# A change to a kernel

A Trainium2 kernel in raw Bass. Each change is traced through the code before it is run; then its result is given, and at the end why.

## The inputs

From the reference program:

~~~python
D_MODEL = 1024
BATCH = 1
SEQ = 512
DEPTH = 2
POOL_GROUPS = 4
POOL_GROUP_DIM = 64
POOL_WINDOWS = (2, 4, 8, 16)
D_POOL = POOL_GROUPS * POOL_GROUP_DIM
D_CONV = 256
CONV_WIDTH = 31
N_HEADS = 8
N_KV_HEADS = 2
HEAD_DIM = 64
D_ATTN = N_HEADS * HEAD_DIM
D_KV = N_KV_HEADS * HEAD_DIM
IDX_HEADS = 8
IDX_DIM = 64
TOPK_MAX = 256
Q_BLOCK = 128
ROPE_THETA = 10000.0
N_BRANCH = 3
IN_SIZES = (D_POOL, 2 * D_CONV, D_ATTN, D_KV, D_KV, IDX_HEADS * IDX_DIM, IDX_DIM, IDX_HEADS, N_BRANCH * D_MODEL)
D_IN = sum(IN_SIZES)
D_FF = 2816
FFN_CONV_WIDTH = 3
LN_EPS = 1e-5
DEEPNORM_ALPHA = (2 * DEPTH) ** 0.25
DEEPNORM_BETA = (8 * DEPTH) ** -0.25
GRID_W = 64
CTX_LEN = 256
N_EVEN = (DEPTH + 1) // 2
N_ODD = DEPTH // 2
EPS = 1e-6
RWKV_HEAD = 64
RWKV_HEADS = (3 * D_MODEL // 4) // RWKV_HEAD
RWKV_W = RWKV_HEADS * RWKV_HEAD
LORA_W = 64
LORA_A = 64
FOUR_GROUPS = 4
FOUR_W = D_MODEL - RWKV_W
FOUR_GROUP_W = FOUR_W // FOUR_GROUPS
MIX_W = RWKV_W + FOUR_W
RWKV_GN_EPS = 64e-5
def setup_inputs(seed=0):
    out = dict(first_inputs(seed))
    for name, value in second_inputs(seed + 1).items():
        if name != "x":
            out[name + "_2"] = value
    return out
def setup_inputs(seed=0):
    import zlib
    import numpy as np
    out = dict(_drawn_inputs(seed))
    spreads = {}
    factors = {'b_in': 4.073,
     'conv_dw_b': 5.036,
     'conv_ln_g': 8.0,
     'conv_ln_b': 8.0,
     'ffn_dw_b': 4.527,
     'ev_w2_2': 5.599,
     'ev_lnx_b_2': 4.477}
    for name, (base, spread) in spreads.items():
        noise = np.random.default_rng([zlib.crc32(name.encode()), seed]).standard_normal(out[name].shape)
        drawn = base * np.exp(spread * noise) if base else spread * noise
        out[name] = __import__('jax').numpy.asarray(drawn.astype(out[name].dtype))
    for name, factor in factors.items():
        out[name] = (out[name] * factor).astype(out[name].dtype)
    return out
~~~

## The kernel

This version passes the check below. Parts that the changes do not touch are left out, as marked.

~~~python
import math
from contextlib import ExitStack, contextmanager
import numpy as np
import concourse.bass as bass
from concourse import mybir
F32 = mybir.dt.float32
F32R = mybir.dt.float32r
I32 = mybir.dt.int32
ALU = mybir.AluOpType
ACT = mybir.ActivationFunctionType
AX_X = mybir.AxisListType.X
P = 128
D = 1024
KD = D // P
L = 512
DEPTH = 2
POOL_WINDOWS = (2, 4, 8, 16)
POOL_TAIL = max(POOL_WINDOWS)
D_CONV = 256
TAPS = 31
HEADS, HEAD_DIM = 8, 64
# ... lines 22 to 27 left out
CTX = 256
T2 = CTX + L
GRID_W = 64
RW_HEADS = 12
RW_PAIRS = RW_HEADS // 2
RWKV_W = RW_HEADS * 64
N_SHIFT = 3 * RWKV_W + 256
CH = 64
NCH = T2 // CH
# ... lines 37 to 126 left out
    sems, held, turn = [], None, 0
# ... lines 128 to 131 left out
def stage(nc, names, ahead=None):
    ctx = ExitStack()
    Used.turn = 1 - Used.turn
    sems = []
    if ahead:
        sems += ahead.sems
        ctx.push(ahead.held)
    sems += [ctx.enter_context(nc.semaphore(f"{n}_{Used.turn}")) for n in names.split()]
    with nc.Block() as block:
        if Used.sems:
            @block.gpsimd
            def _(pool):
                clear(pool, Used.sems)
        yield block, sems
    if Used.held:
        Used.held.close()
    Used.sems, Used.held = sems, ctx
# ... lines 149 to 154 left out
    Used.sems, Used.held = [], None
# ... lines 156 to 181 left out
        last = nc.tensor.matmul(out[32 * j:32 * j + 32, :], mean_w[:, 0:32], x[:, n * j:n * j + n], start=start, stop=stop)
    return last
def to_all_rows(nc, banks, strips, pick):
    for j in range(4):
        ps = slice(32 * j, 32 * j + 32)
        last = nc.tensor.matmul(banks[:, j, 0:strips.shape[1]], pick[ps, :], strips[ps, :], start=True, stop=True)
# ... lines 188 to 190 left out
def four_banks(psum, first):
    return psum[:, 512 * first:512 * first + 2048].rearrange("p (j n) -> p j n", j=4)
class Deviation:
    NAMES = "dev_summed dev_safe dev_root dev_inverted dev_spread "
    COUNT = 5
# ... lines 196 to 215 left out
def norm_stats(nc, x, sq, room, psum, common, eps, ahead):
# ... lines 217 to 220 left out
    with stage(nc, "strips_ready strips_taken mean_ready centered squared hi_made " + Deviation.NAMES) as (block, sems):
# ... lines 222 to 257 left out
class NormEnd:
    NAMES = "norm_scaled norm_shifted norm_rounded norm_rested "
    COUNT = 4
# ... lines 261 to 290 left out
class Ring:
    def __init__(self, nc, ctx, name, landing, width, split=2):
        sb = lambda what, n, dt: ctx.enter_context(nc.sbuf_tensor(f"{name}_{what}", [P, n, width], dt))
# ... lines 294 to 306 left out
        self.sems = [self.held.enter_context(nc.semaphore(f"ahead{Ahead.turn}_landed{i}")) for i in range(ring.landing)]
# ... lines 308 to 319 left out
class Products:
    def __init__(self, nc, sems, ring, loads, groups, psum, regions, raw_tiles=(), both=(), ahead=None, pieces=1, need=None):
# ... lines 322 to 328 left out
        for i, parts in enumerate(loads):
# ... lines 330 to 332 left out
        self.last_of = {g[0]: i for i, g in enumerate(groups)}
        self.split_tiles = [t for t in range(len(loads)) if t not in raw_tiles]
        self.split_at = {t: i for i, t in enumerate(self.split_tiles)}
        self.whole = set(raw_tiles) | set(both)
        self.first = min(ring.split, len(self.split_tiles))
        self.sent, self.made = (n, ahead.split) if ahead else (0, 0)
        self.pieces = 1 if self.made else pieces
        self.finals = [i for i, x in enumerate(groups) if x[2]]
        self.region_at = [sum(x[2] is not None for x in groups[:i]) for i in range(len(groups))]
# ... lines 342 to 355 left out
    def load(self, sp, start=0, stop=None):
        n = self.ring.landing
        for i in range(max(start, self.sent), len(self.loads) if stop is None else stop):
# ... lines 359 to 388 left out
    def wait_lo(self, engine, i):
        if i < self.made:
            return
        if i < self.first:
            engine.wait_ge(self.first_lo_done, self.count(i))
        else:
            engine.wait_ge(self.lo_done, i - self.first + 1)
# ... lines 396 to 403 left out
    def split_first(self, dve):
        for i in range(self.made, self.first):
            self.make_lo(dve, self.nc.vector, i, self.first_lo_done)
    def split_lo(self, pool):
        for i in range(self.first, len(self.split_tiles)):
# ... lines 409 to 426 left out
        last = self.issue(pe, g, products, 0, raw, hi, lo, by_piece)
# ... lines 428 to 438 left out
        last = self.issue(pe, g, products[a:b], a, None, self.ring.hi[i], self.ring.lo[i], False)
        if part == parts - 1:
            last.then_inc(self.ready, 1)
    def issue(self, pe, g, products, first, raw, hi, lo, by_piece):
        for i, issue in enumerate(products, first):
# ... lines 444 to 449 left out
def block_of(at, k, n, left=0, width=None):
    def place(slot):
        view = slot[:, at:at + k * n].rearrange("p (k n) -> p k n", k=k)
        return view if width is None else view[:, :, left:left + width]
# ... lines 454 to 456 left out
class Modulation:
    NAMES = "rows_ready rows_taken mod_turned mod_taken "
    COUNT = 4
# ... lines 460 to 475 left out
    def make(self, pe, i):
# ... lines 477 to 480 left out
        for k in range(KD):
            strip = slice(32 * (k % STRIPS), 32 * (k % STRIPS) + 32)
# ... lines 483 to 501 left out
def ffn(nc, ring, loads, groups, n_up, thirds, psum, u, cv, hidden, h, col, kept_norm, next_norm, ahead, norm_of, next_tiles, mod_of, mod_after, silu, silu_dram):
    names = Products.names(ring, ahead) + NormEnd.NAMES + "step convolved activated multiplied rounded parted silu_landed "
    with stage(nc, names + Modulation.landing(1) + Modulation.NAMES, ahead) as (block, sems):
# ... lines 505 to 508 left out
        s.first = s.made + 1
        norm = norm_of(s.more[:NormEnd.COUNT])
        step, convolved, activated, multiplied, rounded, parted, silu_landed = s.more[NormEnd.COUNT:NormEnd.COUNT + 7]
        mod = mod_of(s.more[NormEnd.COUNT + 8:], s.more[NormEnd.COUNT + 7:NormEnd.COUNT + 8], 6, 7)
        mod_at = {g: i for i, g in enumerate(mod_after)}
# ... lines 514 to 607 left out
def between(nc, pool_in, pool_w, pw, pool_y, conv, o, sq, column, psum, common, col, parts, ahead):
    mean, mean_w = psum[:, 0:L], common["mean_conv"]
    pooled_at = lambda c: psum[:, (2 + c) * 512:(3 + c) * 512]
    names = ("pool_w_landed pooled pool_scaled mean_ready centered squared scaled silu_done "
             "o_rounded pool_rounded conv_rounded weights_hi " + Deviation.NAMES)
    V, S = nc.vector, nc.scalar
    rest = lambda c, x: V.tensor_tensor(parts[1][:, c, :], x, parts[0][:, c, :].bitcast(F32), ALU.subtract)
    with stage(nc, names) as (block, sems):
# ... lines 616 to 626 left out
        def _(pe):
# ... lines 628 to 631 left out
            for c in range(2):
                for half in range(2):
                    ps = slice(64 * half, 64 * half + 64)
                    last = nc.tensor.matmul(pooled_at(c)[ps, :], pool_w[ps, c, :], pool_in[ps, c, :], start=True, stop=True)
# ... lines 636 to 688 left out
def merge_and_out(nc, ring, loads, groups, n_merge, psum, gates, early, y3, merged, wo_parts, h, ahead, next_tiles):
    with stage(nc, Products.names(ring, ahead) + "step opened merged rounded rested", ahead) as (block, sems):
# ... lines 691 to 753 left out
def attention(nc, l, q, kd, qi, ki, v, wi, o, psum, common, ring, loads, groups, evacuate, ahead):
    ident = common["ident"]
    with ExitStack() as ctx:
        sb = lambda name, shape: ctx.enter_context(nc.sbuf_tensor(f"{name}{l}", shape, F32))
# ... lines 758 to 773 left out
        with stage(nc, Products.names(ring, ahead) + names, ahead) as (block, sems):
# ... lines 775 to 780 left out
            half_of = lambda h: slice(64 * (h % 2), 64 * (h % 2) + 64)
# ... lines 782 to 788 left out
            def _(pe):
                def scores(b, h):
                    n, ps = b * HEADS + h, half_of(h)
                    if n >= 2:
                        pe.wait_ge(scores_taken, n - 1)
                    nc.tensor.matmul(score_bank(n, (b + 1) * P), q[ps, h // 2, b * P:(b + 1) * P],
                                     kd[ps, h // 4, 0:(b + 1) * P], start=True, stop=True).then_inc(scores_ready, 1)
                def logits(b, i):
                    n, h = (b - 1) * HEADS + i, i ^ 1
                    ps = half_of(h)
                    if n >= 2:
                        pe.wait_ge(logits_taken, n - 1)
                    nc.tensor.matmul(logit_bank(n, (b + 1) * P), qi[ps, h // 2, b * P:(b + 1) * P],
                                     ki[ps, 0:(b + 1) * P], start=True, stop=True).then_inc(logits_ready, 1)
# ... lines 803 to 938 left out
def dense(nc, offset, n_k, moving, step=256, columns=None, start=True, stop=True):
    def product(k, i, which, part):
        def issue(raw, hi, lo, region):
            at = offset + k * step
            to = region[:, columns[0]:columns[1]] if columns else region
            return nc.tensor.matmul(to, (hi, lo)[which][:, at:at + P], moving(k)[part],
                                    start=start and k == 0 and i == 0, stop=stop and k == n_k - 1 and i == 2)
        return issue
    return [product(k, i, which, part) for k in range(n_k) for i, (which, part) in enumerate(((0, 0), (0, 1), (1, 0)))]
# ... lines 948 to 967 left out
def begin(nc, w, table, common, psum, h, norm_columns, mod, places, dram, ahead):
    V, S, PE = nc.vector, nc.scalar, nc.tensor
# ... lines 970 to 974 left out
    with ExitStack() as ctx:
        sb = lambda name, shape, dt=F32: ctx.enter_context(nc.sbuf_tensor("start_" + name, shape, dt))
# ... lines 977 to 990 left out
        with stage(nc, names + Deviation.NAMES + Modulation.landing(tiles) + Modulation.NAMES) as (block, sems):
# ... lines 992 to 1031 left out
            def _(pe):
                def turn_chunk(i, tokens, c):
                    if i >= 4:
                        pe.wait_ge(chunk_taken, i - 3)
                    for b in range(tokens.shape[1]):
                        last = PE.transpose(chunk_bank(i, L)[:, b * P:(b + 1) * P], tokens[:, b, c * P:(c + 1) * P], ident)
# ... lines 1038 to 1040 left out
                for i in range(2):
                    last = PE.transpose(psum[:, 3 * 512 + i * P:3 * 512 + (i + 1) * P], rows[:, i, :], ident)
# ... lines 1043 to 1069 left out
            def _(act):
# ... lines 1071 to 1077 left out
                for i, name in enumerate(("c", "c_ctx")):
                    S.activation(silu_c[:, :, i], columns[:, at[name]:at[name] + KD], ACT.Silu).then_inc(silu_ready, 1)
                for i, name in enumerate(("ln_in_g", "ln_in_b")):
# ... lines 1081 to 1151 left out
def first_block_layer(nc, ctx, l, w, h, gates, rstd, parts, common, psum, rope_dram, columns, last_norm, mod, mod_tiles, silu_dram, ring,
# ... lines 1153 to 1182 left out
    with ctx:
        sb = lambda name, shape: ctx.enter_context(nc.sbuf_tensor(f"{name}{l}", shape, F32))
# ... lines 1185 to 1194 left out
        with ExitStack() as inner:
# ... lines 1196 to 1210 left out
            def index_keys():
                def product(k, i, which, part):
                    return lambda raw, hi, lo, region: nc.tensor.matmul(
                        region[0:KI_WI, :], (hi, lo)[which][:, k * KI_WI:(k + 1) * KI_WI], moving(k)[part],
                        start=k == 0 and i == 0, stop=k == KD - 1 and i == 2)
                return [product(k, i, which, part) for k in range(KD) for i, (which, part) in enumerate(((0, 0), (0, 1), (1, 0)))]
            groups = [(g, index_keys() if kind == "ki" else dense(nc, 0, KD, moving, step=P), "act") for g, (kind, _) in enumerate(what)]
# ... lines 1218 to 1220 left out
            for g, (kind, i) in enumerate(what):
# ... lines 1222 to 1225 left out
            turns_of = lambda g: [n for n, turn in enumerate(turns) if turn[0] == g]
            done_at = {w_: g for g, w_ in enumerate(what)}
            keys_copied, index_copied = done_at["qi", 1], done_at["qi", 3]
            def evacuate(g, region):
                kind, i = what[g]
                if kind in home:
                    to = home[kind](i)
                    rows_ = slice(0, to.shape[0])
# ... lines 1234 to 1242 left out
            names = (Products.names(ring, tiles) + "rows_zeroed rows_landed rope_landed columns_turned columns_ready turned turn_taken "
                     "copies_landed step " + NormEnd.NAMES)
            with stage(nc, names, tiles) as (block, sems):
                s = Products(nc, sems, ring, loads, groups, psum, [(512 * b, 512) for b in ((0, 5, 1, 2, 3, 4) if l else range(6))], ahead=tiles)
                s.first = s.made + 1
# ... lines 1248 to 1310 left out
                def _(dve):
# ... lines 1312 to 1354 left out
                    for i in range(2):
                        dve.wait_ge(s.by_act, s.evacuated(done_at[("pool", i)], "act"))
                        a, b = sums[:, 0, :], sums[:, 1, :]
                        for half in range(2):
                            ps = slice(64 * half, 64 * half + 64)
                            src, shift, which = pool_in[ps, i, :], 1, 0
                            win = POOL_WINDOWS[2 * i + half]
                            while shift < win:
                                dst = sums[ps, which, :]
                                chain.then(nc.vector.tensor_tensor(dst[:, shift:], src[:, shift:], src[:, 0:L - shift], ALU.add))
                                chain.then(nc.vector.tensor_copy(dst[:, 0:shift], src[:, 0:shift]))
                                src, which, shift = dst, 1 - which, 2 * shift
                            cut = common["pool_cut"][ps, i * POOL_TAIL:(i + 1) * POOL_TAIL]
                            x = pool_in[ps, i, :]
                            other = sums[ps, which, 0:POOL_TAIL]
                            chain.then(nc.vector.tensor_tensor(other, src[:, 0:POOL_TAIL], cut, ALU.mult))
                            chain.then(nc.vector.scalar_tensor_tensor(x[:, POOL_TAIL:], src[:, POOL_TAIL:], 1.0 / win,
                                                                      x[:, POOL_TAIL:], ALU.mult, ALU.subtract))
                            chain.then(nc.vector.tensor_tensor(x[:, 0:POOL_TAIL], other, x[:, 0:POOL_TAIL], ALU.subtract))
# ... lines 1374 to 1384 left out
        with ExitStack() as inner:
# ... lines 1386 to 1393 left out
            loads = [[(block_of(P * at_, n, P), outs[j][:, :, P * m:P * m + P]) for j, (at_, n) in enumerate(merging)] for m in range(KD)]
# ... lines 1395 to 1407 left out
    with ExitStack() as inner:
# ... lines 1409 to 1420 left out
        groups += [(n_up + 3 * m + i, dense(nc, 0, b - a, of_third(a), step=P, start=a == 0, stop=b == KF), "dve" if b == KF else None)
                   for m in range(KD) for i, (a, b) in enumerate(thirds)]
# ... lines 1423 to 1430 left out
SPLIT = ((0, CTX), (CTX, T2))
LEVELS = (2, 4, 8, 16, 32)
def wide(psum, i):
    return psum[:, i * 1024 + 1024 - T2:(i + 1) * 1024]
def even_sums(nc, last_norm, mod, coef, room, sq, kept, kept_dram, h, xc, xc_dram, mus, stats, strips, at, psum, common, ahead):
# ... lines 1436 to 1438 left out
    n, m = L // 4, T2 // 4
    sums, mean = psum[:, 0:n], four_banks(psum, 1)[:, :, 0:n]
    means, roots, next_roots, spare = strips[:, 0:n], strips[:, n:2 * n], strips[:, 2 * n:2 * n + m], cols(strips, 2 * n + m)
    names = ("kept_landed context_landed strips_ready strips_taken mean_ready centered old_squared scaled squared context_squared hi_made biased "
             + Deviation.NAMES + Deviation.NAMES.replace("dev_", "next_"))
    with stage(nc, names) as (block, sems):
# ... lines 1445 to 1447 left out
        after = Deviation(nc, sems[17:], psum, 0, 4, common["strips"], next_roots, EPS2)
# ... lines 1449 to 1532 left out
def even_products(nc, w, u_dram, gates_dram, hn, gated, lora, w2, masks, parts, ring, loads, tables, raw, stats, mus, h, xc,
                  psum, common, coef, k_k, inv_norms, ahead):
    V, S, PE = nc.vector, nc.scalar, nc.tensor
# ... lines 1536 to 1538 left out
    spans = ((0, slice(CTX, T2), h), (1, slice(0, CTX), xc))
    groups = [(i, over_chunks(nc, 0, range(KD), parts, SPLIT, P), "act") for i in range(30)]
# ... lines 1541 to 1543 left out
    with stage(nc, Products.names(ring, ahead) + names, ahead) as (block, sems):
        s = Products(nc, sems, ring, loads, groups, psum, [(1024 * r + 1024 - T2, T2) for r in range(3)], ahead=ahead)
        s.first = s.made + 1
        (scaled, shifted, rounded, rest_dve, rest_pool, step, mixed, tables_landed, late_landed, by_channel, z_taken, by_token,
         gate_done, spilled, squared, norms_summed, norms_out, roots_out, *stored) = s.more
        norms = psum[:, 6 * 512:6 * 512 + T2 // 4]
# ... lines 1550 to 1555 left out
        def _(sp):
# ... lines 1557 to 1564 left out
            sp.dma_start(w2[:, 0, :], w["ev_w2_2"][0].rearrange("d k n -> (d k) n")).then_inc(late_landed, 16)
            sp.dma_start(w2[:, 1, :], w["ev_a2_2"][0].rearrange("d k n -> (d k) n")).then_inc(late_landed, 16)
# ... lines 1567 to 1575 left out
        def _(pe):
            first_two(pe, s, KD, 3, lambda c: pe.wait_ge(rest_pool if c % 2 else rest_dve, c // 2 + 1))
            for g in range(2, len(groups)):
                s.multiply(pe, g)
                for i in channel_items(g):
# ... lines 1581 to 1586 left out
                    PE.matmul(channel_bank(i), gated[:, 6 + j, t * P:(t + 1) * P], ch, start=True, stop=True).then_inc(by_channel, 1)
                if g in token_after:
# ... lines 1589 to 1592 left out
                    for table, t0, nt, a, b in ((ctx_table, 0, 2, 0, CTX), (seq_table, 2, 4, CTX, T2)):
                        for part in range(2):
                            for t in range(nt):
                                last = PE.matmul(token_out[:, a:b], z[:, j, t0 + t, part * P:(part + 1) * P], table[:, part, t, :],
# ... lines 1597 to 1606 left out
        def _(act):
# ... lines 1608 to 1618 left out
            for g in range(len(groups)):
# ... lines 1620 to 1646 left out
                if m == 20:
                    act.wait_ge(mixed, 20)
                    S.activation(lora[:, 0, :], lora[:, 0, :], ACT.Tanh)
# ... lines 1650 to 1658 left out
        def _(dve):
# ... lines 1660 to 1668 left out
            for m in range(20):
# ... lines 1670 to 1674 left out
                x, y = raw[:, m % 2, :], u[:, m % 4, :] if m < 18 else lora[:, m - 18, :]
# ... lines 1676 to 1681 left out
                for i, (dst, src, j) in enumerate(pairs):
# ... lines 1683 to 1697 left out
def even_layer(nc, w, h, last_norm, mod, xc, xc_dram, kept, kept_dram, common, psum, columns, at, coef):
    col = lambda name, i=0: cols(columns, at[name] + i)
    spill = lambda name, chunks, tokens=T2: nc.dram_tensor(name + "_spill", [P, chunks, tokens], F32, kind="Internal").ap()
    gates_dram, u_dram, o_dram = spill("gates", 8), spill("mixed", 18), spill("recurrence", RW_PAIRS)
    with ExitStack() as ctx:
        sb = lambda name, *shape: ctx.enter_context(nc.sbuf_tensor("second_" + name, [P, *shape], F32))
        m0, m1 = CONST_AT["upper"][0], CONST_AT["dft_ch"][0]
        masks, w2, lora, inv_norms = sb("masks", m1 - m0), sb("w2", 2, RWKV_W), sb("lora", 2, T2), sb("inv_norms", T2 // 4)
        with ExitStack() as inner:
            sbi = lambda name, *shape: inner.enter_context(nc.sbuf_tensor("second_" + name, [P, *shape], F32))
            hn, gated = sbi("mixed_in", KD, T2)[:, :, :], sbi("gated", 10, T2)[:, :, :]
            tables = sbi("dft_channels", 2 * P)[:, :], sbi("dft_seq", 2, 4, L)[:, :, :, :], sbi("dft_ctx", 2, 2, CTX)[:, :, :, :]
            parts = [inner.enter_context(nc.sbuf_tensor(n, [P, KD, T2], F32R))[:, :, :] for n in ("hn_hi", "hn_lo")]
            ring = Ring(nc, inner, "even", 3, KD * P)
            raw, mus = sbi("raw", 2, T2)[:, :, :], sbi("mus", 7, 20)[:, :, :]
# ... lines 1713 to 1717 left out
            even_products(nc, w, u_dram, gates_dram, hn, gated, lora[:, :, :], w2[:, :, :], masks[:, :], parts, ring, loads, tables, raw,
                          stats, mus, h, xc, psum, common, coef, lambda c: col("k_k", c), inv_norms[:, :], ahead)
        rwkv(nc, w, u_dram, o_dram, common, psum, col, at, columns, masks, w2, lora, inv_norms)
    return o_dram, gates_dram
def halves_matmul(nc, out, lhsT, rhs, start=True, stop=True, crossed=False):
    for hf in range(2):
        ps, to = slice(64 * hf, 64 * hf + 64), 1 - hf if crossed else hf
        last = nc.tensor.matmul(out[64 * to:64 * to + 64, :], lhsT[ps, :], rhs[ps, :], start=start, stop=stop)
# ... lines 1726 to 1729 left out
class Steps:
    NAMES = "p_ready p_taken u_ready u_taken s_ready state_ready state_scaled y_summed s_begun out_ready o_added "
    COUNT = 11
# ... lines 1733 to 1754 left out
        last = halves_matmul(nc, self.y_of(k), self.u_sb, b.mats[:, slot_of(self.i, n), CH:2 * CH], start=True, stop=False)
# ... lines 1756 to 1760 left out
        last = halves_matmul(self.nc, self.y_of(k), self.v(k), self.buf.ntrk[:, slot_of(self.i, self.order[k]), CH:],
                             start=False, stop=True, crossed=True)
# ... lines 1763 to 1825 left out
class Operands:
    def __init__(self, sb):
# ... lines 1828 to 1830 left out
        self.v_tok = sb("v_tok", 2, NCH, CH)
        self.put, self.st = sb("put", 3, CH), sb("st", 2, CH)
        self.o, self.decay = sb("o", 2, T2), sb("decay", 3, NCH)
SLOTS = 2 * NCH
GROUPS = NCH // 4
def slot_of(i, j):
    return (NCH * i + j) % SLOTS
def chunk_order(d):
    n = CTX // CH
    return list(range(NCH)) if d == 0 else list(range(n - 1, -1, -1)) + list(range(NCH - 1, n - 1, -1))
def rwkv(nc, w, u_dram, o_dram, common, psum, col, at, columns, masks, w2, lora, inv_norms):
    passes = 2 * RW_PAIRS
    with ExitStack() as ctx:
        sb = lambda name, *shape: ctx.enter_context(nc.sbuf_tensor("second_" + name, [P, *shape], F32))
        m0 = CONST_AT["upper"][0]
        mask = lambda name: masks[:, CONST_AT[name][0] - m0:sum(CONST_AT[name]) - m0]
        rkv = sb("rkv", 3, T2)
# ... lines 1848 to 1853 stand in the diff
        NORM_LOADS = 16 * (4 + 4 - SPLIT[1][0] // (T2 // 4) + 1)
        V, S, PE, G = nc.vector, nc.scalar, nc.tensor, nc.gpsimd
        by_chunk = lambda x: x.rearrange("p (n t) -> p n t", t=CH)
        r, k0, v = rkv[:, 0, :], rkv[:, 1, :], rkv[:, 2, :]
        triple = lambda p: u_dram[:, 0:18, :].rearrange("p (s c) t -> p s c t", s=3)[:, :, p, :]
        eye = mask("eye64")
# ... lines 1860 to 1865 stand in the diff
                     "rising exps_ready k_ready bonus_in bonus_ready step rkv_landed stored ")
            COUNT = 14
            PHASES = 12
            def __init__(self, sems, i, stores=None):
                (self.w_projected, self.a_projected, self.sg_ready, self.a_ready,
                 self.norm_ready, self.sums_ready, self.rising, self.exps_ready, self.k_ready,
                 self.bonus_in, self.bonus_ready, self.step, self.rkv_landed, self.stored) = sems
                self.p, self.d = divmod(i, 2)
                self.phases = self.PHASES if i < passes else 0
                self.region = wide(psum, 2)
                self.k = k_forward if self.d == 0 else sg
                self.loads = self.d == 0 and self.p < RW_PAIRS
                self.stores = stores
                ar, bk = buf.ar[:, i % 3, :, :], buf.bk[:, i % 2, :, :]
                self.a_op, self.r_op, self.b_op, self.k_op = ar[:, :, 0:CH], ar[:, :, CH:], bk[:, :, 0:CH], bk[:, :, CH:]
                self.decay = buf.decay[:, i % 3, :]
                self.n_sums = 1 if self.d == 0 else 2
            def load(self, sp):
                if self.loads:
                    sp.dma_start(rkv[:, :, :], triple(self.p)).then_inc(self.rkv_landed, 16)
                if self.stores is not None:
                    sp.dma_start(o_dram[:, self.stores, :], buf.o[:, self.stores % 2, :]).then_inc(self.stored, 16)
# ... lines 1888 to 1899 stand in the diff
                        pe.wait_ge(norms_landed, NORM_LOADS)
                    for j, (lo_, hi_) in enumerate(SPLIT):
                        ps = slice(32 * j, 32 * j + 32)
                        last = PE.matmul(self.region[:, lo_:hi_], pick_rows[ps, p * P:(p + 1) * P], norm_rows[ps, lo_:hi_], start=True, stop=True)
                    last.then_inc(self.norm_ready, 1)
                if phase == 5 and d == 1:
                    pe.wait_ge(self.a_ready, 1)
                    pe.wait_ge(self.bonus_in, 1)
                    project(self.region, common["head_sum"], cum[:, :]).then_inc(self.bonus_ready, 1)
            def act(self, act, phase):
                p, d = self.p, self.d
                if phase == 0:
                    act.wait_ge(self.w_projected, 1)
                    S.activation(sg[:, :], self.region, ACT.Sigmoid, bias=col("w0", 6 * d + p)).then_inc(self.sg_ready, 1)
                if phase == 1:
                    act.wait_ge(self.a_projected, 1)
                    S.activation(a[:, :], self.region, ACT.Sigmoid, bias=col("a0", 6 * d + p)).then_inc(self.a_ready, 1)
# ... lines 1917 to 1959 left out
                    V.tensor_tensor(o, self.region, v, ALU.mult)
                if phase == 9:
                    dve.wait_ge(self.exps_ready, 2)
                    V.scalar_tensor_tensor(self.a_op, by_chunk(kk[:, :]), -1.0, by_chunk(e2[:, :]), ALU.mult, ALU.mult)
                if phase == 10:
                    chain.then(V.tensor_tensor(a[:, :], kk[:, :], a[:, :], ALU.mult))
                if phase == 11:
                    V.tensor_tensor(self.b_op, by_chunk(a[:, :]), by_chunk(e3[:, :]), ALU.mult)
            def pool(self, pool, phase):
                if phase == 6:
                    if self.loads:
                        pool.wait_ge(self.rkv_landed, 16)
                    pool.wait_ge(self.exps_ready, 1)
                    G.tensor_tensor(self.r_op, by_chunk(r), by_chunk(e1[:, :]), ALU.mult)
                if phase == 8:
                    pool.wait_ge(self.k_ready, 1)
                    G.tensor_tensor(self.k_op, by_chunk(self.k[:, :]), by_chunk(e3[:, :]), ALU.mult)
            def due(self, place, places):
                return range(self.phases * place // places, self.phases * (place + 1) // places)
        def first_terms():
            with stage(nc, Terms.NAMES + "norms_landed") as (block, sems):
                terms, norms_landed = Terms(sems[:Terms.COUNT], 0), sems[Terms.COUNT]
                @block.sync
                def _(sp):
                    terms.load(sp)
                    for j in range(4):
                        n = T2 // 4
                        sp.dma_start(norm_rows[0:32, n * j:n * j + n], inv_norms[32 * j:32 * j + 32, :]).then_inc(norms_landed, 16)
                    n = T2 // 4
# ... lines 1989 to 1995 stand in the diff
                        terms.pe(pe, phase, norms_landed)
                @block.scalar
                def _(act):
                    for phase in range(terms.phases):
                        terms.act(act, phase)
                @block.gpsimd
                def _(pool):
                    for phase in range(terms.phases):
                        terms.pool(pool, phase)
                @block.vector
                def _(dve):
                    chain = Chain(dve, terms.step)
                    chain.then(V.memset(reset[:, :], 1.0))
                    chain.then(V.memset(by_chunk(reset[:, :])[:, :, 0:1], 0.0))
                    chain.then(V.tensor_scalar(omka[:, :], columns[:, at["k_a"]:at["k_a"] + RW_PAIRS], -1.0, 1.0, ALU.mult, ALU.add))
                    for phase in range(terms.phases):
                        terms.dve(dve, phase, chain)
        def products(i):
# ... lines 2014 to 2023 left out
            slots = lambda g: slice(slot_of(i, starts[g]), slot_of(i, starts[g]) + 4)
            own = lambda g: slice(4 * g, 4 * g + 4)
# ... lines 2026 to 2034 left out
            with stage(nc, names + Terms.NAMES + Steps.NAMES) as (block, sems):
                (unit_ready, taken_act, taken_dve, wt_scaled, wt_begun, w_begun, masked, y_ready, y_taken, w_ready,
                 w_added, wt_turned) = sems[:12]
                terms = Terms(sems[12:12 + Terms.COUNT], i + 1, p - 1 if d == 1 and p else None)
                rec = Steps(nc, sems[12 + Terms.COUNT:], i - 1, buf, psum)
                slots_of_steps = len(units) + 2 * (len(rounds) + 1)
                @block.sync
                def _(sp):
                    terms.load(sp)
                @block.tensor
                def _(pe):
                    def beside(place):
                        for phase in terms.due(place, PLACES):
                            terms.pe(pe, phase)
# ... lines 2049 to 2051 left out
                    for n, (g, what) in enumerate(units):
# ... lines 2053 to 2055 left out
                        for c in range(4):
                            x, b_, k_ = starts[g] + c, slice(0, CH), slice(CH, 2 * CH)
# ... lines 2058 to 2100 left out
                def _(act):
                    def beside(place):
                        for phase in terms.due(place, PLACES):
                            terms.act(act, phase)
# ... lines 2105 to 2107 left out
                    for n, (g, what) in enumerate(units):
# ... lines 2109 to 2128 left out
                def _(dve):
                    chain = Chain(dve, terms.step)
                    def beside(place):
                        for phase in terms.due(place, PLACES):
                            terms.dve(dve, phase, chain)
# ... lines 2134 to 2139 left out
                    for n, (g, what) in enumerate(units):
# ... lines 2141 to 2151 left out
                    for n in range(len(rounds) + 1):
# ... lines 2153 to 2159 left out
                        if n:
                            level, g = rounds[n - 1]
                            dve.wait_ge(w_ready, n)
                            w_ = buf.wb[:, slots(g), CH:] if level < last_level else buf.wb[:, slots(g), 0:CH]
                            V.tensor_tensor(w_, w_, bank_w(n), ALU.add).then_inc(w_added, 1)
                        steps(len(units) + 2 * n + 1)
                @block.gpsimd
                def _(pool):
# ... lines 2168 to 2180 left out
                    for place in range(UNIT_PLACES):
                        for phase in terms.due(place, PLACES):
                            terms.pool(pool, phase)
                    for n in range(len(rounds) + 1):
                        if 2 <= n < len(rounds):
                            off_diagonal(n)
                        for phase in terms.due(UNIT_PLACES + n, PLACES):
                            terms.pool(pool, phase)
# ... lines 2189 to 2191 left out
        with stage(nc, "stored " + Steps.NAMES) as (block, sems):
# ... lines 2193 to 2210 left out
def over_chunks(nc, offset, order, parts, split, step):
    made = []
    for n, k in enumerate(order):
        for a, b in split:
            for i, (which, part) in enumerate(((0, 0), (0, 1), (1, 0))):
                def issue(raw, hi, lo, region, n=n, k=k, a=a, b=b, i=i, which=which, part=part):
                    at = offset + k * step
                    return nc.tensor.matmul(region[:, a:b], (hi, lo)[which][:, at:at + P], parts[part][:, k, a:b],
# ... lines 2219 to 2221 left out
class Tail:
    def __init__(self, nc, ctx):
# ... lines 2224 to 2226 left out
        self.q, self.k, self.v, self.g = view(q, RET_HEADS, L), view(k, RET_HEADS, T2), view(v, 6, D), view(g, RET_HEADS, L)
        self.by_768, self.k_room = view(v, KD, T2), self.room[:, k:k + QB * D]
        self.u = [self.room[:, q + T2 * c:q + T2 * (c + 1)] for c in range(5)] + [self.room[:, g + T2:g + 2 * T2]]
        self.rows = self.room[:, g + 2 * T2:g + 3 * T2]
        self.stats = self.room[:, g:g + T2]
        self.axial, self.rope_t, self.swapped = (view(g + T2 + 2 * L * i, 2, L) for i in range(3))
        self.strips = self.room[:, g + T2 + 6 * L:g + T2 + 6 * L + T2 // 4]
        self.spare = self.room[:, g + T2 + 6 * L + T2 // 4:g + T2 + 6 * L + T2 // 4 + 1]
def even_end(nc, w, tail, parts, ring, o_dram, h, xc, xc_dram, gates_dram, psum, common, col):
    V, S, PE = nc.vector, nc.scalar, nc.tensor
# ... lines 2237 to 2240 left out
    groups = [(m // 2, over_chunks(nc, m % 2 * P, order, parts, SPLIT, 256), "act") for m in range(KD)]
    names = ("fourier_landed gates_landed context_landed rows_landed mean_ready centered squared spread scaled gated_ready rounded "
             "rest " + " ".join(f"o_landed{c}" for c in range(RW_PAIRS)) + " " + Deviation.NAMES)
    with stage(nc, Products.names(ring) + names) as (block, sems):
        s = Products(nc, sems, ring, loads, groups, psum, [(1024 * r + 1024 - T2, T2) for r in (2, 3)])
        s.first = 2
# ... lines 2247 to 2267 left out
        def _(pe):
            def mean(c):
# ... lines 2270 to 2272 left out
                for a, b in SPLIT:
                    last = PE.matmul(wide(psum, c % 2)[:, a:b], common["head_mean"], u[c][:, a:b], start=True, stop=True)
# ... lines 2275 to 2287 left out
            def sum_of(m):
                pe.wait_ge(s.by_act, m + 1)
                return sum_in_strips(nc, psum[:, 0:T2 // 4], common["mean_d"], sq[:, m, :], m == 0, m == KD - 1)
# ... lines 2291 to 2362 left out
def residual_and_sums(nc, tail, h, xc, psum, common, coef, ahead):
    V, S, PE = nc.vector, nc.scalar, nc.tensor
    out, sq = tail.k, tail.by_768
    gains = coef[:, 0, 2, :, :]
    with stage(nc, "scaled updated squared hi_made " + Deviation.NAMES + " next_summed next_safe next_root next_inverted next_spread") as (block, sems):
        scaled, updated, squared, hi_made = sems[:4]
        dev = Deviation(nc, sems[4:9], psum, 0, 0, common["strips"], tail.strips, EPS2)
        after = Deviation(nc, sems[9:], psum, 4, 4, common["strips"], tail.strips, EPS2)
# ... lines 2371 to 2410 left out
def odd_products(nc, w, tail, parts, ring, loads, h, xc, psum, common, coef, ahead):
    V, S, PE = nc.vector, nc.scalar, nc.tensor
# ... lines 2413 to 2416 left out
    def by_token(t):
        def product(kc, i, which, part):
            return lambda raw, hi, lo, region: PE.matmul(
                region[:, 512:768], parts[part][:, kc, t * P:(t + 1) * P],
                (hi, lo)[which][:, kc * 256:(kc + 1) * 256], start=kc == 0 and i == 0, stop=kc == KD - 1 and i == 2)
        return [product(kc, i, which, part) for kc in range(KD)
                for i, (which, part) in enumerate(((0, 0), (0, 1), (1, 0)))]
    for i in range(16):
# ... lines 2425 to 2430 left out
        for m in range(2):
            split = SPLIT if kind == "k" else SPLIT[1:]
# ... lines 2433 to 2443 left out
    roped = [(g, q[:, i, :] if kind == "q" else k[:, i, CTX:]) for g, (kind, i, _) in enumerate(what) if kind in "qk"]
    rope_at = {g: n for n, (g, _) in enumerate(roped)}
    rope_of_all = len(groups) - KD - 1
    first_key = next(g for g, x in enumerate(what) if x[0] == "k")
    names = ("axial_landed scaled shifted rounded rest_dve rest_pool context_scaled context_shifted context_rounded context_rest "
             "swap_used rope_done step swapped0 swapped1")
    with stage(nc, Products.names(ring, ahead) + names, ahead) as (block, sems):
        regions = [(1024 * r + 1024 - T2, T2) for r in range(4)]
# ... lines 2452 to 2455 left out
        s.first = s.made
        (axial_landed, scaled, shifted, rounded, rest_dve, rest_pool, context_scaled, context_shifted, context_rounded, context_rest,
         swap_used, rope_done, step, *swapped) = s.more
        seq, ctx_ = slice(CTX, T2), slice(0, CTX)
# ... lines 2460 to 2537 left out
def retention(nc, w, tail, ring, rows, strips, psum, common, lg, ahead):
    V, S, PE = nc.vector, nc.scalar, nc.tensor
    q, k, v, y = tail.q, tail.k, tail.v, tail.g
    chunks, ident = T2 // P, common["ident"]
    with ExitStack() as ctx:
        sb = lambda name, *shape: ctx.enter_context(nc.sbuf_tensor("retention_" + name, [P, *shape], F32))
# ... lines 2544 to 2550 left out
        with stage(nc, names) as (block, sems):
# ... lines 2552 to 2557 left out
            turned = psum[:, 0:T2].rearrange("p (c n) -> p c n", c=chunks)
# ... lines 2559 to 2578 left out
            def _(pe):
                def turn(hd):
                    if hd:
                        pe.wait_ge(k_taken, hd)
                    for c in range(chunks):
                        last = PE.transpose(turned[:, c, :], k[:, hd, c * P:(c + 1) * P], ident)
                    last.then_inc(k_turned, 1)
                def states(hd):
# ... lines 2587 to 2590 left out
                    for c in (0, 1, 2, 5, 3, 4):
                        a, b = (0, 1) if c == 2 else (1, 2) if c == 5 else (0, 2)
                        last = PE.matmul(psum[:, sums_of[c]:sums_of[c] + P * (b - a)], k_tokens[:, hd % 2, c, :],
# ... lines 2594 to 2596 left out
                def score(hd):
                    if hd:
                        pe.wait_ge(weighted, hd)
                    for b in range(QB):
                        ps = slice(b * P, (b + 1) * P)
                        last = PE.matmul(scores[:, ps], k[:, hd, CTX + b * P:CTX + (b + 1) * P], q[:, hd, ps], start=True, stop=True)
                    last.then_inc(scores_ready, 1)
                def outputs(hd):
# ... lines 2605 to 2609 left out
                    for b in range(QB):
                        ps = slice(b * P, (b + 1) * P)
                        PE.matmul(result[:, ps], v[:, 2 + b, hd * P:(hd + 1) * P], weighed[:, hd % 2, ps], start=True, stop=False)
                        for side in range(2):
                            last = PE.matmul(result[:, ps], state[:, hd % 2, b, side, :], q_scaled[:, hd % 2, side, ps], start=False, stop=side == 1)
# ... lines 2615 to 2633 left out
            def _(act):
# ... lines 2635 to 2639 left out
                def scale_values(hd):
                    for side in range(2):
                        to, of = v_scaled[:, hd % 2, :, side, :], v[:, :, hd * P:(hd + 1) * P]
                        near = slice(1, 5) if side == 0 else slice(2, 6)
# ... lines 2644 to 2732 left out
def end_of_all(nc, w, out, tail, ring, rows, strips, parts, loads, h, psum, common, coef, ahead):
    V, S, PE = nc.vector, nc.scalar, nc.tensor
# ... lines 2735 to 2738 left out
    after_names = Deviation.NAMES.replace("dev_", "after_")
    gain = coef[:, 1, 2, 0, :]
    with stage(nc, Products.names(ring, ahead) + names + Deviation.NAMES + after_names, ahead) as (block, sems):
        s = Products(nc, sems, ring, loads, groups, psum, [(512 * b, L) for b in (4, 5, 7)], ahead=ahead)
        s.first = s.made + 1
        spread, scaled, rounded, rest_dve, rest_pool, normed, updated, updated_pool, turned, taken, stored = s.more[:11]
        dev = Deviation(nc, s.more[11:16], psum, 6, 0, common["strips"], strips[:, 0, :], EPS2)
        after = Deviation(nc, s.more[16:], psum, 6, 0, common["strips"], strips[:, 1, :], EPS2)
# ... lines 2747 to 2766 left out
        def _(pe):
# ... lines 2768 to 2788 left out
            for c in range(KD):
# ... lines 2790 to 2792 left out
                for b in range(QB):
                    last = PE.transpose(by_token(c)[:, b * P:(b + 1) * P], h[:, c, b * P:(b + 1) * P], common["ident"])
# ... lines 2795 to 2834 left out
def second_block(nc, w, out, h, last_norm, mod, common, psum, kept_dram, xc_dram):
    with ExitStack() as ctx:
        sb = lambda name, shape: ctx.enter_context(nc.sbuf_tensor("second_" + name, shape, F32))
# ... lines 2838 to 2843 left out
        with ExitStack() as inner:
            parts = [inner.enter_context(nc.sbuf_tensor(n, [P, KD, T2], F32R))[:, :, :] for n in ("tail_hi", "tail_lo")]
# ... lines 2846 to 2863 left out
def program(nc, w, out):
    with ExitStack() as ctx:
        sb = lambda name, shape, dt=F32: ctx.enter_context(nc.sbuf_tensor(name, shape, dt))
# ... lines 2867 to 2905 left out
~~~

## The check

Each version is built for the chip and then run in the instruction-level simulator with its race detector on. The run must end, and the outputs must be finite and agree with the reference within bounds. A version can fail by a data race, a semaphore race, a deadlock, NaN or inf, wrong values, a read of memory that it has not written, or a refusal by the build. The simulator fills memory that was never written with NaN and refuses most reads of bytes that still belong to an earlier tile.

## Change 1, to the kernel above

~~~diff
--- before.py
+++ after.py
@@ -1848,6 +1848,7 @@
         reset, sg, cum, a, kk, e1, e2, e3, tmp = (sb(n, T2) for n in "reset sg cum a kk e1 e2 e3 tmp".split())
         k_forward = sb("k_forward", T2)
         norm_rows, pick_rows = sb("norm_rows", T2), sb("pick_rows", RW_PAIRS * P)
+        w2_other, lora_other = sb("w2_other", 2, RWKV_W), sb("lora_other", 2, T2)
         buf = Operands(sb)
         y, off = sb("y", NCH, CH), sb("off", 2, 4, CH)
         omka = sb("omka", RW_PAIRS)
@@ -1860,6 +1861,12 @@
         def project(region, lhsT, rhs):
             for lo_, hi_ in SPLIT:
                 last = PE.matmul(region[:, lo_:hi_], lhsT, rhs[:, lo_:hi_], start=True, stop=True)
+            return last
+        def project_lora(region, which, p, d, first):
+            ds_, other = slice(64 * d, 64 * d + 64), slice(64 - 64 * d, 128 - 64 * d)
+            for n, (lo_, hi_) in enumerate(SPLIT):
+                ps, w_, x_ = (other, w2_other, lora_other) if n and not first else (ds_, w2, lora)
+                last = PE.matmul(region[:, lo_:hi_], w_[ps, which, p * P:(p + 1) * P], x_[ps, which, lo_:hi_], start=True, stop=True)
             return last
         class Terms:
             NAMES = ("w_projected a_projected sg_ready a_ready norm_ready sums_ready "
@@ -1888,12 +1895,11 @@
                     sp.wait_ge(self.stored, 16)
             def pe(self, pe, phase, norms_landed=None):
                 p, d = self.p, self.d
-                ds_ = slice(64 * d, 64 * d + 64)
                 if phase == 0:
-                    project(self.region, w2[ds_, 0, p * P:(p + 1) * P], lora[ds_, 0, :]).then_inc(self.w_projected, 1)
+                    project_lora(self.region, 0, p, d, norms_landed is not None).then_inc(self.w_projected, 1)
                 if phase == 1:
                     pe.wait_ge(self.sg_ready, 1)
-                    project(self.region, w2[ds_, 1, p * P:(p + 1) * P], lora[ds_, 1, :]).then_inc(self.a_projected, 1)
+                    project_lora(self.region, 1, p, d, norms_landed is not None).then_inc(self.a_projected, 1)
                 if phase == 3 and d == 0:
                     pe.wait_ge(self.a_ready, 1)
                     if norms_landed is not None:
@@ -1989,7 +1995,11 @@
                     for j in range(SPLIT[1][0] // n, 4):
                         sp.dma_start(norm_rows[32:64, n * j:n * j + n], inv_norms[32 * j:32 * j + 32, :]).then_inc(norms_landed, 16)
                     sp.dma_start(pick_rows[:, :], w["head_rows"][:, 0:RW_PAIRS * P]).then_inc(norms_landed, 16)
-                    sp.wait_ge(norms_landed, NORM_LOADS)
+                    for d in range(2):
+                        ps, other = slice(64 * d, 64 * d + 64), slice(64 - 64 * d, 128 - 64 * d)
+                        sp.dma_start(w2_other[other, :, :], w2[ps, :, :]).then_inc(norms_landed, 16)
+                        sp.dma_start(lora_other[other, :, :], lora[ps, :, :]).then_inc(norms_landed, 16)
+                    sp.wait_ge(norms_landed, NORM_LOADS + 64)
                 @block.tensor
                 def _(pe):
                     for phase in range(terms.phases):
~~~

### Trace

1. The diff, hunk by hunk.
 - Hunk 1 adds SBUF tensors `w2_other` and `lora_other`, [128, 2, 768] F32 each, 6144 bytes a partition each.
 - Hunk 2 adds `project_lora`, which takes the second column range of `SPLIT` from `w2_other` and `lora_other` when `first` is false.
 - Hunk 3 drops `ds_` from `Terms.pe` and makes phases 0 and 1 call `project_lora`. `w_projected` and `a_projected` still get one increment each.
 - Hunk 4 adds four DMAs on the sync queue of `first_terms`, each adding 16 to `norms_landed`, and raises the sync engine's own wait to `NORM_LOADS + 64`.

2. Space. The addition is 12288 bytes. The rwkv tensors share the outer `masks, w2, lora, inv_norms` with the earlier inner scope of `even_layer`, which is closed before `rwkv` starts. That inner scope holds hn 24576, gated 30720, tables 1024 + 16384 + 4096, parts 49152, raw 6144 and mus 560, plus a ring of 4096-byte tiles. Without the ring this is 132656 bytes. The printed rwkv tensors are rkv 9216, nine of 3072 (27648), k_forward, norm_rows and pick_rows 9216, y 3072, off 2048, v_tok 6144, o 6144, put 768, st 512, decay 144 and omka 24. These make 64936 bytes. Some operand lines (1828 to 1830) are left out. These (`ar` three deep and `bk` two deep at 12 x 128 floats, `wb`, `mats`, `ntrk` over 24 slots) take about 80 KB more. With the new 12288 bytes that stays near 157 KB, against about 161 KB with seven ring tiles. No space fault appears, though the exact total cannot be formed.

3. Do the copies hold the right rows? For d = 0, `ps` = 0:64 and `other` = 64:128, so `w2_other[64:128]` gets `w2[0:64]`. For d = 1, `other` = slice(0, 64) and `w2_other[0:64]` gets `w2[64:128]`. `project_lora` with d = 0 reads `w2_other[64:128]` and `lora_other[64:128]`; with d = 1 it reads 0:64. Both operands start on the same partition, 64 or 0, and each holds direction d's data. The index `p * P:(p + 1) * P` ends at 768 for p = 5, inside the 768 columns. Values agree.

4. Are the sources final when copied? `w2` is loaded and `lora[:, 0, :]` gets its Tanh in the stage of `even_products`, before the stage of `first_terms`. The replaced product read those same tensors in phase 0 without a wait in the new stage, so completion has to come from the earlier stage and its block end. The copy is a read of both, and the first stage's matmuls also only read them. These two reads, both of SBUF, do not conflict.

5. Are the copies written before they are read? `first_terms` passes `norms_landed`, so `norms_landed is not None` is true, `first` is true, and `(other, w2_other, lora_other) if n and not first` picks `w2` and `lora`. Later calls `terms.pe(pe, phase)` give `first` false and read the copies. Before that stage the sync engine runs `sp.wait_ge(norms_landed, NORM_LOADS + 64)`. The total must be checked against it.
 `T2 // 4` = 192 and `SPLIT[1][0] // 192` = 1. The first loop makes 4 DMAs, the second (j = 1, 2, 3) makes 3, and `pick_rows` makes 1: 8 DMAs, 128. `NORM_LOADS` = 16 * (4 + 4 - 1 + 1) = 128. The new loop makes 2 * 2 = 4, 64 more. The end value is 192, equal to the sync wait. No hang, and the copies have landed at the end of the stage.

6. PSUM. `wide(psum, 2)` is columns 2304 to 3072. Range (0, 256) is 2304:2560 in bank 4; range (256, 768) is 2560:3072 in bank 5. In a later stage the two matmuls use different row halves, for d = 0 rows 0:64 into bank 4 and rows 64:128 into bank 5. The Trainium skill's PSUM page warns that TensorE writes from different row tiles into one bank and quadrant collide. Can this pair do so? No, the banks differ. Phase 1 repeats the same row choice per bank and comes after `pe.wait_ge(self.sg_ready, 1)`, which follows ScalarE's read of the whole region. Each product has start and stop true and is at most 512 wide. The increment is on the last matmul, and matmuls complete in program order.

7. Leftovers of `ds_`. The printed rest of `pe` uses `ps` from `slice(32 * j, 32 * j + 32)` in phase 3 and `project` in phase 5. Neither uses `ds_`.

8. Who else waits on `norms_landed`? In phase 3 with d = 0 the tensor engine runs, unchanged, `pe.wait_ge(norms_landed, NORM_LOADS)`, that is 128, and then reads `norm_rows[ps, lo_:hi_]` and `pick_rows[ps, ...]`. Before the change 128 was the full count of all eight loads. Now twelve DMAs add up to 192. Does anything keep the four new ones from adding before that wait passes?
 The sync queue issues `norm_rows` (7), `pick_rows` (1), then the four copies, with no wait between `pick_rows` and `sp.dma_start(w2_other[other, :, :], ...)`. The copies' sources are ready at stage start, and no engine signal holds them back. The only wait is after all twelve. So all twelve may be in flight together.

9. Would queue order make the first eight finish first? The Trainium skill's DMA page says completion is not FIFO per issuing engine, and that DMAs in flight on one semaphore can fill each other's counts. For example, `pick_rows` may have 15 of 16 engine increments while a copy has given one: the value is 128 and the PE passes with part of `pick_rows` missing. More simply, seven of the eight loads plus one finished copy also give 7 * 16 + 16 = 128. The page also says HWDGE writes 16 - k at once when fewer than 16 engines are used. The suspicion stands: the wait at 128 can be met by different sets of increments.

10. Does `pe.wait_ge(self.a_ready, 1)` before it cover the loads? It orders the PE after ScalarE's sigmoid in phase 1, which depends on PE products of `w2` and `lora`, not on any of these DMAs. The sync wait of 192 signals nobody inside the stage. So nothing else orders the norm loads before the phase 3 matmuls.

11. Weighing. The addresses, counts at stage end, banks and space all close. The fault is the unchanged 128 threshold on a semaphore that now collects 192 from twelve unordered DMAs. The ambiguous wait exists on every schedule. The stale read of `norm_rows` or `pick_rows` behind it is its consequence, and occurs as an actual bad value only on some timings. The forecast is a semaphore race reported at the tensor engine's wait, with a data race on `norm_rows` or `pick_rows` the second possibility.

Verdict before the run: it fails with a semaphore race (chance of passing: 6 in 100).

### Result

The version failed with a semaphore race.

~~~text
SemaphoreRace: PE (I-17502) waits for semaphore $135 norms_landed_1 >= 128, which can be met by SP (I-17480) (incremented it to 16), SP (I-17481) (incremented it to 32), SP (I-17482) (incremented it to 48), SP (I-17483) (incremented it to 64), SP (I-17484) (incremented it to 80), SP (I-17485) (incremented it to 96), SP (I-17486) (incremented it to 112), SP (I-17487) (incremented it to 128) and also by SP (I-17484) (incremented it to 80), SP (I-17485) (incremented it to 96), SP (I-17486) (incremented it to 112), SP (I-17487) (incremented it to 128), SP (I-17488) (incremented it to 144), SP (I-17489) (incremented it to 160), SP (I-17490) (incremented it to 176), SP (I-17491) (incremented it to 192): on hardware the wait may pass after either.
~~~

## Trying a fix

Steps 8 and 9 found it: PE's wait `norms_landed_1 >= 128` can be met by SP's I-17480 to I-17487, or with copies I-17488 to I-17491 counted. The patch makes PE wait for all 192, keeping the copies in flight together; only PE's wait stops short.

~~~diff
--- before.py
+++ after.py
@@ -1904,5 +1904,5 @@
                     pe.wait_ge(self.a_ready, 1)
                     if norms_landed is not None:
-                        pe.wait_ge(norms_landed, NORM_LOADS)
+                        pe.wait_ge(norms_landed, NORM_LOADS + 64)
                     for j, (lo_, hi_) in enumerate(SPLIT):
                         ps = slice(32 * j, 32 * j + 32)
~~~

Twelve DMAs add 16 each, so 192 is reached only when every load and copy has landed; no subset meets the wait. None of the copies waits on PE, so no cycle arises. What remains is a fault hidden behind this one: space was estimated with operand lines left out, though the run got as far as this wait. The row halves write different banks, 4 and 5, and the copies hold matching rows. Chance of passing: 91 in 100.

The patched version passed the check.

The pass confirms that no race is reported once the tensor engine's wait asks for 192, and that no fault of banks or values hid behind it in the simulator; the patched version was not run on a chip. The patch cures the fault but orders more than needed: phase 3 reads `norm_rows` and `pick_rows`, yet now also waits for four copies it does not read, giving up that possible overlap.

## Why change 1 failed

Increments that a wait does not count are safe if they are ordered after the wait, or after the increments it does count; the four copies were ordered after neither. Before the change the threshold was the semaphore's final value, so it could only mean all eight loads. The Trainium skill's DMA page supplies the hardware side: DMAs in flight on one semaphore can fill each other's counts. A chip could therefore be harmed; not run.

The trace in hindsight. The forecast was right. Step 8 decided it by asking who else waits on `norms_landed`, and step 9 supplied the rule and the arithmetic. The message's alternative set is also eight DMAs, but four loads and four copies where step 9 has seven loads and one copy; it is of the same kind. The ring share behind "seven ring tiles" in step 2 and the operand buffers there rest on left-out lines. Step 4 relies on the end of the earlier stage, also left out. The patched version keeps the copies and `project_lora`, so the check settles the source and bank doubts of steps 3, 4 and 6 for the simulator only. The data race that step 11 puts second would follow from the same early wait, and the raised threshold removes its cause too.

To carry over. When DMAs are added to a semaphore that already counts others, find every wait on it, on every engine; a threshold below the new total can be met by a different set of DMAs unless the added ones are ordered after that wait or after the DMAs that it counts. Where they are not, order them so, raise the threshold to the new total, or use a separate semaphore.
